# Split of the first `end` load into a 96-partition DMA and a regrouped 32-partition DMA on one semaphore

A Trainium2 kernel in Tile, reviewed for correctness before it was run.

## The reference

~~~python
import numpy as np
def setup_inputs():
    batch, seq, dim = 32, 512, 1024
    return {
        "x": np.random.randn(batch, seq, dim).astype(np.float32),
        "multiplier": 0.5,
    }
def reference(x: np.ndarray, multiplier: float) -> np.ndarray:
    return (np.sum(x, axis=-1) * multiplier).astype(np.float32)
import numpy as _np_drawn
_drawn = setup_inputs
def setup_inputs():
    _np_drawn.random.seed(59236596)
    return _drawn()
~~~

## The kernel before

This version passed the check below.

~~~python
from contextlib import ExitStack
import concourse.bass as bass
import concourse.tile as tile
from concourse import mybir
from concourse._compat import with_exitstack
@with_exitstack
def tile_sum_mul_kernel(
    ctx: ExitStack,
    tc: tile.TileContext,
    x: bass.AP,
    multiplier: float,
    out: bass.AP,
):
    nc = tc.nc
    tc.close()
    tc.compile()
    nc.switch_body("work")
    P = nc.NUM_PARTITIONS
    fp32 = mybir.dt.float32
    ADD = mybir.AluOpType.add
    x_flat = x.flatten_outer_dims()
    N, D = x_flat.shape
    rows = N // P
    out_flat = out.rearrange("b s -> (b s)")
    mul = float(multiplier)
    B = 16
    n_blocks = rows // B
    assert N == P * rows and rows == n_blocks * B
    Q = 32
    sizes = [B - 1] + [B] * (n_blocks - 2)
    own = 1 + sum(sizes)
    x_rows = x_flat[P : P * own, :].rearrange("(p c) d -> p c d", p=P)
    x_last = x_flat[P * own : N, :].rearrange("(p c) d -> p c d", p=P)
    out_head = out_flat[0:P].rearrange("(q c) -> q c", c=Q)
    out_rows = out_flat[P : P * own].rearrange("(p c) -> p c", p=P)
    out_last = out_flat[P * own : N].rearrange("(p c) -> p c", p=P)
    def sbuf(name, *shape):
        return ctx.enter_context(nc.sbuf_tensor(name, list(shape), fp32)).ap()
    bufs = 3
    buf = [sbuf(f"xb{i}", P, B, D) for i in range(bufs)]
    sums = sbuf("sums", P, rows)
    res = sbuf("res", P, rows)
    head = sbuf("head", P, 1, D)
    column = sbuf("column", P, Q)
    row = sbuf("row", P, Q)
    cuts = [384, 736, D]
    at = 368
    end = sbuf("end", P, at + D - cuts[1])
    def sem(name):
        return nc.alloc_semaphore(name=name)
    dve_done = sem("dve_done")
    act_done = sem("act_done")
    counts = {"dve": 0, "act": 0}
    def marks(i, engine):
        s = dve_done if engine == "dve" else act_done
        i.then_inc(s, 1)
        counts[engine] += 1
        return counts[engine]
    def load(name, dst, src, free=None, behind=None):
        landed = sem(name)
        i = nc.sync.dma_start(out=dst, in_=src)
        if free is not None:
            i.wait_op(dve_done, free, "sem-ge")
        if behind is not None:
            i.wait_op(behind, 16, "sem-ge")
        i.then_inc(landed, 16)
        return landed
    def act_row(t, r, dst):
        return nc.scalar.activation(
            out=t[:, r, :],
            in_=t[:, r, :],
            func=mybir.ActivationFunctionType.Copy,
            scale=mul,
            accum_out=dst,
        )
    def dve_sum(row, dst, scale):
        mid = row.shape[-1] // 2
        return nc.vector.tensor_tensor_reduce(
            out=row[:, 0:mid],
            in0=row[:, 0:mid],
            in1=row[:, mid:],
            scale=scale,
            scalar=0.0,
            op0=ADD,
            op1=ADD,
            accum_out=dst,
        )
    landed_head = load("landed_head", head[:, 0, :], x_flat[0:P, :])
    cleared = marks(nc.vector.memset(column, 0.0), "dve")
    nc.scalar.wait_ge(landed_head, 16)
    nc.scalar.wait_ge(dve_done, cleared)
    summed = marks(act_row(head, 0, column[:, 0:1]), "act")
    turned = nc.vector.transpose(out=row, in_=column)
    turned.wait_op(act_done, summed, "sem-ge")
    marks(turned, "dve")
    freed = []
    blocks = []
    for b, n in enumerate(sizes):
        c0 = 1 + sum(sizes[:b])
        t = buf[b % bufs][:, 0:n, :]
        landed = load(
            f"landed{b}",
            t,
            x_rows[:, c0 - 1 : c0 - 1 + n, :],
            freed[b - bufs] if b >= bufs else None,
        )
        blocks.append(landed)
        h = n if b < n_blocks - 2 else n // 2
        nc.vector.wait_ge(landed, 16)
        done = marks(
            nc.vector.reduce_sum(
                out=sums[:, c0 : c0 + h], in_=t[:, 0:h, :], axis=mybir.AxisListType.X
            ),
            "dve",
        )
        freed.append(done)
        scaled = nc.vector.tensor_single_scalar(
            out=res[:, c0 : c0 + h],
            in_=sums[:, c0 : c0 + h],
            scalar=mul,
            op=mybir.AluOpType.mult,
        )
        scaled.wait_op(dve_done, done, "sem-ge")
        early_dve = marks(scaled, "dve")
        if h < n:
            nc.scalar.wait_ge(landed, 16)
            for r in range(h, n):
                i = act_row(t, r, res[:, c0 + r : c0 + r + 1])
            early_act = marks(i, "act")
    c0 = own
    t = buf[(n_blocks - 1) % bufs]
    nc.sync.wait_ge(dve_done, freed[n_blocks - 1 - bufs])
    flat = t.rearrange("p c d -> p (c d)")
    flat_last = x_last.rearrange("p c d -> p (c d)")
    bounds = [0, 10 * D, 14 * D, 15 * D + cuts[0]]
    landed = [
        load(f"landed_p{k}", flat[:, lo:hi], flat_last[:, lo:hi], free, behind)
        for k, (lo, hi, free, behind) in enumerate(
            zip(
                bounds[:-1],
                bounds[1:],
                (None, None, freed[n_blocks - 3]),
                (None, blocks[n_blocks - 3], None),
            )
        )
    ]
    landed_end = [
        load(f"landed_e{k}", end[:, to : to + hi - lo], x_last[:, B - 1, lo:hi], free, behind)
        for k, (to, lo, hi, free, behind) in enumerate(
            (
                (0, cuts[0], cuts[1], None, blocks[n_blocks - 2]),
                (at, cuts[1], D, freed[n_blocks - 2], None),
            )
        )
    ]
    nc.sync.wait_ge(dve_done, early_dve)
    early = nc.sync.dma_start(out=out_rows, in_=res[:, 1:own])
    early.wait_op(act_done, early_act, "sem-ge")
    early_stored = sem("early_stored")
    early.then_inc(early_stored, 16)
    first = nc.sync.dma_start(out=out_head, in_=row[0:P:Q, :])
    first_stored = sem("first_stored")
    first.then_inc(first_stored, 16)
    summed_up = sem("summed_up")
    on_act = {1, 4, 7, 9, 13, 14}
    for k, (lo, hi) in enumerate(((0, 10), (10, 14), (14, 15))):
        on = [r for r in range(lo, hi) if r in on_act]
        nc.scalar.wait_ge(landed[k], 16)
        for r in on:
            i = act_row(t, r, res[:, c0 + r : c0 + r + 1])
        if k == len(landed) - 1:
            i.then_inc(summed_up, 1)
        on = [r for r in range(lo, hi) if r not in on_act]
        nc.vector.wait_ge(landed[k], 16)
        for r in on:
            dve_sum(t[:, r, :], res[:, c0 + r : c0 + r + 1], mul)
    dve_sum(t[:, B - 1, 0 : cuts[0]], end[:, at - 2 : at - 1], 1.0)
    nc.vector.wait_ge(landed_end[0], 16)
    second = dve_sum(end[:, 0 : cuts[1] - cuts[0]], end[:, at - 1 : at], 1.0)
    second.then_inc(landed_end[1], 1)
    final = dve_sum(end[:, at - 2 :], res[:, rows - 1 : rows], mul)
    final.wait_op(landed_end[1], 17, "sem-ge")
    final.then_inc(summed_up, 1)
    store = nc.sync.dma_start(out=out_last, in_=res[:, own:])
    store.wait_op(summed_up, 2, "sem-ge")
    stored = sem("stored")
    store.then_inc(stored, 16)
    nc.sync.wait_ge(early_stored, 16)
    nc.sync.wait_ge(first_stored, 16)
    nc.sync.drain()
    nc.sync.wait_ge(stored, 16)
    def start_loads_at_entry(nc_):
        entry, *rest = nc_.main_func.blocks
        is_sp = lambda i: i.engine == mybir.EngineType.SP
        is_load = lambda i: type(i).__name__ == "InstDMACopy"
        for block in rest:
            body = list(block.instructions)
            own = [i for i in body if is_sp(i)]
            if not any(is_load(i) for i in own):
                continue
            lead = []
            for i in own:
                if not is_load(i) or i.sync_info.on_wait:
                    break
                lead.append(i)
            names = {i.name for i in lead}
            block.instructions = [i for i in body if i.name not in names]
            head = list(entry.instructions)
            at = next(
                k for k, i in enumerate(head) if is_sp(i) and type(i).__name__ == "InstDrain"
            )
            entry.instructions = head[:at] + lead + head[at:]
            return
    nc.at_finalize(start_loads_at_entry)
_INS = ['x', 'multiplier']
_OUTS = [((32, 512), 'float32')]
_NUMBERS = {'multiplier': 0.5}
def kernel(**inputs):
    import numpy as _np
    import concourse.bacc as _bacc
    import concourse.tile as _tile
    from concourse import mybir as _mybir
    from concourse.bass_utils import run_bass_kernel_spmd as _run
    nc = _bacc.Bacc("TRN2", target_bir_lowering=False, num_devices=1)
    arrays, args = {}, []
    for name in _INS:
        if name in _NUMBERS:
            args.append(_NUMBERS[name])
            continue
        a = _np.ascontiguousarray(inputs[name])
        if a.dtype.kind in "iu":
            a = a.astype(_np.int64)
        arrays[f"in_{name}_dram"] = a
        args.append(nc.dram_tensor(f"in_{name}_dram", a.shape, _mybir.dt.from_np(a.dtype), kind="ExternalInput").ap())
    for i, (shape, dtype) in enumerate(_OUTS):
        dt = _mybir.dt.from_np(_np.dtype(dtype))
        args.append(nc.dram_tensor(f"out_{i}_dram", shape, dt, kind="ExternalOutput").ap())
    with _tile.TileContext(nc) as tc:
        tile_sum_mul_kernel(tc, *args)
    r = _run(nc, [arrays], core_ids=[0])
    got = tuple(r.results[0][f"out_{i}_dram"] for i in range(len(_OUTS)))
    return got[0]
~~~

## The change

The load of columns 384 to 736 of the last row into `end` becomes two transfers. Partitions 0 to 95 go in one ordinary DMA. Partitions 96 to 127 go in a second DMA, regrouped with `K, F = 8, 4` so that its outer dimension is 8 and the work is spread over DMA engines in a chosen proportion. Both transfers count on the same semaphore, and VectorE now waits for 32 before it sums the piece.

~~~diff
--- before.py
+++ after.py
@@ -143,16 +143,31 @@
                 (None, blocks[n_blocks - 3], None),
             )
         )
     ]
+    K, F = 8, 4
+    cut = P - K * F
+    def load_end(name, to, lo, hi, free, behind):
+        landed = load(
+            name,
+            end[0:cut, to : to + hi - lo],
+            x_last[0:cut, B - 1, lo:hi],
+            free,
+            behind,
+        )
+        nc.sync.dma_start(
+            out=end[cut:P, to : to + hi - lo].rearrange("(f k) c -> k f c", k=K),
+            in_=x_last[cut:P, B - 1, lo:hi].rearrange("(f k) c -> k f c", k=K),
+        ).then_inc(landed, 16)
+        return landed
     landed_end = [
-        load(f"landed_e{k}", end[:, to : to + hi - lo], x_last[:, B - 1, lo:hi], free, behind)
-        for k, (to, lo, hi, free, behind) in enumerate(
-            (
-                (0, cuts[0], cuts[1], None, blocks[n_blocks - 2]),
-                (at, cuts[1], D, freed[n_blocks - 2], None),
-            )
-        )
+        load_end("landed_e0", 0, cuts[0], cuts[1], None, blocks[n_blocks - 2]),
+        load(
+            "landed_e1",
+            end[:, at : at + D - cuts[1]],
+            x_last[:, B - 1, cuts[1] : D],
+            freed[n_blocks - 2],
+        ),
     ]
     nc.sync.wait_ge(dve_done, early_dve)
     early = nc.sync.dma_start(out=out_rows, in_=res[:, 1:own])
     early.wait_op(act_done, early_act, "sem-ge")
@@ -174,9 +189,9 @@
         nc.vector.wait_ge(landed[k], 16)
         for r in on:
             dve_sum(t[:, r, :], res[:, c0 + r : c0 + r + 1], mul)
     dve_sum(t[:, B - 1, 0 : cuts[0]], end[:, at - 2 : at - 1], 1.0)
-    nc.vector.wait_ge(landed_end[0], 16)
+    nc.vector.wait_ge(landed_end[0], 32)
     second = dve_sum(end[:, 0 : cuts[1] - cuts[0]], end[:, at - 1 : at], 1.0)
     second.then_inc(landed_end[1], 1)
     final = dve_sum(end[:, at - 2 :], res[:, rows - 1 : rows], mul)
     final.wait_op(landed_end[1], 17, "sem-ge")
~~~

## The check

The check is the build for the chip, then a run in the instruction-level simulator with its race detector on. The run must end, and the outputs must be finite and agree with the reference within bounds. The ways it can end:

A. it passes
B. a data race: two accesses to the same memory (SBUF, PSUM or DRAM) that nothing orders
C. a semaphore race: a wait that different increments can meet, or an increment or clear that is not ordered with a wait and can change what the wait sees
D. deadlock or hang: instructions wait on each other for ever, whether the build finds the cycle, the simulator stops, or the run times out
E. NaN or inf turns up in an output or on the way
F. wrong values: finite, but they differ from the reference by more than the check allows
G. a read of memory that was never written or still holds another tile's data, or an access out of bounds
H. the build refuses the kernel: no space, an operand or instruction that the hardware rules do not allow, or a check of the builder such as low-precision accumulation
I. the chip stops the program with an error

## The review, before the run

**Least trusted place: the SBUF side of the new DMA.** The line is `out=end[cut:P, to : to + hi - lo].rearrange("(f k) c -> k f c", k=K)`.
- `end` is `[128, at + D - cuts[1]]`, which is 368 + 288 = 656 fp32 per partition. `cut` is 96.
- The pattern, as [step, count], is [656, 8], [5248, 4], [1, 352]. Dim 0 steps one partition. Dim 1 steps 8 * 656 elements, a whole eight partitions, in a non-leading dimension.
- The dimensions cannot be merged back into one partition dimension, because `k` is outside `f`.

The Trainium skill ("DMA: Bandwidth & Descriptors") names this shape, an SBUF view like `(k p) f -> p k f`, as one that mis-addresses. The partition comes from dim 0 alone, and later steps run inside that partition's row. It says the blocking belongs in separate DMAs or on the DRAM side. It also says the compiler rejects only the plain transposed form, so a refusal here would have to come from the builder's own rule on DMA operands.

**What follows if the pattern is taken as the chip takes it.**
- Only partitions 96 to 103 are addressed.
- `f` = 1, 2, 3 land 20,992, 41,984 and 62,976 bytes past the row's start in `end`.
- The buffers sum to 3 * 65,536 + 512 + 512 + 4,096 + 128 + 128 + 2,624 = 204,608 bytes per partition. If `end` is placed last, as it is declared, the later runs pass the 224 KiB of a partition.
- Partitions 104 to 127 of `end[:, 0:352]` would never be written. `second = dve_sum(end[:, 0 : cuts[1] - cuts[0]], ...)` would read those unwritten rows.

If the simulator reads the pattern flat, as `partition * row + element`, every row lands at 96 + 8f + k and the values are right. The outcome therefore rests on how the builder and the simulator treat this operand.

**DRAM side.** `x_last` has a row pitch of 16 * 1024, so the source is [16384, 8], [131072, 4], [1, 352]. This is legal, and it matches the destination in shape and order.

**Semaphore counts.** `landed_e0` receives 16 from each of two DMAs. `nc.vector.wait_ge(landed_end[0], 32)` needs both in full, so early increments of one cannot stand in for the other. No other wait uses this semaphore. `landed_e1` still gets 16 from its DMA and 1 from `second`, and `final` waits for 17, unchanged.

**Issue order.** The second DMA carries no wait. It sits behind the first in SP's program order, and that one waits on `blocks[n_blocks - 2]`. Its intended bytes have no earlier writer or reader, so it needs no wait of its own.

**Overlaps as intended.** The new DMA covers columns 0 to 351. The partial sums use columns 366 and 367, and `landed_e1` fills 368 to 655. These are disjoint. A race detector that spreads dim 1 along the row could see something else, which keeps a small chance for a race.

**Deadlock.** `landed_e0` needs block 6 to land, which depends on `freed[3]`, and on SP it sits behind the waits for `freed[4]`, `blocks[5]` and `freed[5]`. `landed_e1` needs `freed[6]`, which VectorE produces before it waits on any tail piece. There is no cycle.

**Entry hoisting.** `start_loads_at_entry` moves only the leading loads without waits and stops at the first load that has one. The new DMA comes far later and stays in place.

**Descriptor count and alignment.** The new transfer has 32 runs of 1,408 bytes, far below any limit. All offsets are fp32-aligned.

**Numerics.** The arithmetic and the order of sums are unchanged. `landed_e1` has the same operands and the same wait as before.

Everything except the SBUF pattern closes. A refusal of that operand at build is the likeliest outcome. Acceptance under a flat reading comes second, and unwritten rows or NaN after it.

Chances: A 29%, B 6%, C 2%, D 2%, E 9%, F 4%, G 10%, H 37%, I 1%.

Forecast: H.

## The result

The version was refused by the build.

~~~text
AssertionError: Cannot rearrange SBTensorHandle or PSumTensorHandle across different partitions
  line 254, in kernel: tile_sum_mul_kernel(tc, *args)
  line 163, in tile_sum_mul_kernel: load_end("landed_e0", 0, cuts[0], cuts[1], None, blocks[n_blocks - 2]),
  line 158, in load_end: out=end[cut:P, to : to + hi - lo].rearrange("(f k) c -> k f c", k=K),
~~~

## The repair

A later version passed the same check. Against the failing version:

~~~diff
--- before.py
+++ after.py
@@ -56,14 +56,18 @@
         i.then_inc(s, 1)
         counts[engine] += 1
         return counts[engine]
-    def load(name, dst, src, free=None, behind=None):
+    def load(name, dst, src, free=None, behind=None, groups=(P,)):
         landed = sem(name)
-        i = nc.sync.dma_start(out=dst, in_=src)
-        if free is not None:
-            i.wait_op(dve_done, free, "sem-ge")
-        if behind is not None:
-            i.wait_op(behind, 16, "sem-ge")
-        i.then_inc(landed, 16)
+        p0 = 0
+        for n in groups:
+            i = nc.sync.dma_start(out=dst[p0 : p0 + n], in_=src[p0 : p0 + n])
+            if free is not None and p0 == 0:
+                i.wait_op(dve_done, free, "sem-ge")
+            if behind is not None and p0 == 0:
+                i.wait_op(behind, 16, "sem-ge")
+            i.then_inc(landed, 16)
+            p0 += n
+        assert p0 == P
         return landed
     def act_row(t, r, dst):
         return nc.scalar.activation(
@@ -133,40 +137,35 @@
     flat = t.rearrange("p c d -> p (c d)")
     flat_last = x_last.rearrange("p c d -> p (c d)")
     bounds = [0, 10 * D, 14 * D, 15 * D + cuts[0]]
+    groups = ((P,), (P,), (P,))
     landed = [
-        load(f"landed_p{k}", flat[:, lo:hi], flat_last[:, lo:hi], free, behind)
-        for k, (lo, hi, free, behind) in enumerate(
+        load(f"landed_p{k}", flat[:, lo:hi], flat_last[:, lo:hi], free, behind, parts)
+        for k, (lo, hi, free, behind, parts) in enumerate(
             zip(
                 bounds[:-1],
                 bounds[1:],
                 (None, None, freed[n_blocks - 3]),
                 (None, blocks[n_blocks - 3], None),
+                groups,
             )
         )
     ]
-    K, F = 8, 4
-    cut = P - K * F
-    def load_end(name, to, lo, hi, free, behind):
-        landed = load(
-            name,
-            end[0:cut, to : to + hi - lo],
-            x_last[0:cut, B - 1, lo:hi],
+    groups_end = (112, 8, 8)
+    landed_end = [
+        load(
+            f"landed_e{k}",
+            end[:, to : to + hi - lo],
+            x_last[:, B - 1, lo:hi],
             free,
             behind,
-        )
-        nc.sync.dma_start(
-            out=end[cut:P, to : to + hi - lo].rearrange("(f k) c -> k f c", k=K),
-            in_=x_last[cut:P, B - 1, lo:hi].rearrange("(f k) c -> k f c", k=K),
-        ).then_inc(landed, 16)
-        return landed
-    landed_end = [
-        load_end("landed_e0", 0, cuts[0], cuts[1], None, blocks[n_blocks - 2]),
-        load(
-            "landed_e1",
-            end[:, at : at + D - cuts[1]],
-            x_last[:, B - 1, cuts[1] : D],
-            freed[n_blocks - 2],
-        ),
+            parts,
+        )
+        for k, (to, lo, hi, free, behind, parts) in enumerate(
+            (
+                (0, cuts[0], cuts[1], None, blocks[n_blocks - 2], groups_end),
+                (at, cuts[1], D, freed[n_blocks - 2], None, (P,)),
+            )
+        )
     ]
     nc.sync.wait_ge(dve_done, early_dve)
     early = nc.sync.dma_start(out=out_rows, in_=res[:, 1:own])
@@ -180,17 +179,17 @@
     on_act = {1, 4, 7, 9, 13, 14}
     for k, (lo, hi) in enumerate(((0, 10), (10, 14), (14, 15))):
         on = [r for r in range(lo, hi) if r in on_act]
-        nc.scalar.wait_ge(landed[k], 16)
+        nc.scalar.wait_ge(landed[k], 16 * len(groups[k]))
         for r in on:
             i = act_row(t, r, res[:, c0 + r : c0 + r + 1])
         if k == len(landed) - 1:
             i.then_inc(summed_up, 1)
         on = [r for r in range(lo, hi) if r not in on_act]
-        nc.vector.wait_ge(landed[k], 16)
+        nc.vector.wait_ge(landed[k], 16 * len(groups[k]))
         for r in on:
             dve_sum(t[:, r, :], res[:, c0 + r : c0 + r + 1], mul)
     dve_sum(t[:, B - 1, 0 : cuts[0]], end[:, at - 2 : at - 1], 1.0)
-    nc.vector.wait_ge(landed_end[0], 32)
+    nc.vector.wait_ge(landed_end[0], 16 * len(groups_end))
     second = dve_sum(end[:, 0 : cuts[1] - cuts[0]], end[:, at - 1 : at], 1.0)
     second.then_inc(landed_end[1], 1)
     final = dve_sum(end[:, at - 2 :], res[:, rows - 1 : rows], mul)
~~~

## Which parts matter

Each of these was run through the same check:

- only the part of the repair at lines 59 to 66 (from `def load(name, dst, src, free=None, behind=None):`) of the failing version: was refused by the build ("IndexError: slice (Some(0), Some(128), None) for dimension 0 is out of range [0, 96] for [96, 352] /   line 258, in kernel: tile_sum_mul_kernel(tc, *args) /   line 167, in tile_sum_mul_kernel: load_end("landed_e0", 0, cuts[0], cuts[1], None, blocks[n_blocks - 2]),")
- only the part of the repair at lines 136 to 138 (from `landed = [`) of the failing version: was refused by the build ("ValueError: not enough values to unpack (expected 5, got 4) /   line 255, in kernel: tile_sum_mul_kernel(tc, *args) /   line 139, in tile_sum_mul_kernel: for k, (lo, hi, free, behind, parts) in enumerate(")
- the repair without its part at lines 144 to 144 (from `)`) of the failing version: was refused by the build ("ValueError: not enough values to unpack (expected 5, got 4) /   line 252, in kernel: tile_sum_mul_kernel(tc, *args) /   line 143, in tile_sum_mul_kernel: for k, (lo, hi, free, behind, parts) in enumerate(")
- the repair without its part at lines 183 to 183 (from `nc.scalar.wait_ge(landed[k], 16)`) of the failing version: passed the check
- the repair without its part at lines 189 to 193 (from `nc.vector.wait_ge(landed[k], 16)`) of the failing version: failed with a semaphore race ("SemaphoreRace: DVE (I-160) waits for semaphore $113 landed_e0 >= 32, which can be met by SP (I-130) (incremented it to 16), SP (I-131) (incremented it to 32) and also by SP (I-131) (incremented it to 32), SP (I-132) (incremented it to 48): on hardware the wait may pass after either.")

## Why

**The fault.** The offending line is `out=end[cut:P, to : to + hi - lo].rearrange("(f k) c -> k f c", k=K),` in `load_end`.

With `cut = P - K * F` = 96, the operand covers partitions 96 to 127 of an SBUF tensor and 352 columns. The pattern splits the 32 partitions into f = 4 groups of k = 8. It keeps k as the leading dimension and moves f behind it. The result would have shape [8, 4, 352], and its second dimension would step eight partitions at a time. The builder does not form such a view: "Cannot rearrange SBTensorHandle or PSumTensorHandle across different partitions".

**How the message arises.** The traceback enters at line 163, the call `load_end("landed_e0", ...)`. The ordinary `load` of partitions 0 to 95 comes first in that function and raised nothing. Line 158 is an argument of the next `nc.sync.dma_start`. The exception is raised while that argument is computed, so this DMA was never created. The `in_=` view, the wait for 32 and the race detector were not reached.

**What removes it.** The repair deletes `load_end` and builds every `landed_e` transfer with `load`. There, `load` loops over `groups` and issues one DMA per contiguous partition slice: `nc.sync.dma_start(out=dst[p0 : p0 + n], in_=src[p0 : p0 + n])`. With `groups_end = (112, 8, 8)` the pieces cover partitions 0 to 111, 112 to 119 and 120 to 127. Each keeps its partitions in dim 0, so nothing is left to refuse. This is a cure: the regrouped SBUF view no longer exists. The partition split also differs from the failing version's 96 + 32.

**What the runs of parts show.**
- The new `load` alone is refused with an IndexError. Its default group takes a slice 0 to 128 of the 96-row `dst` that the old `load_end` passes. That stops before line 158, so the run says nothing about the rearrange.
- The two runs ending in "expected 5, got 4" show only that the loop target `parts` and the extra `groups` in the `zip` belong together. They are plumbing.
- Leaving out the change at line 183 passes. Each entry of `groups` is `(P,)`, so `16 * len(groups[k])` is still 16. By the same arithmetic the `landed[k]` half of the lines 189 to 193 part changes nothing.
- Leaving out the lines 189 to 193 part fails with a semaphore race. Three DMAs now take `landed_e0` to 16, 32 and 48, while VectorE still waits for 32. The third DMA's increments can help meet that wait before an earlier piece is complete. The value 48 is needed by the three-way split and has no part in the original refusal.

**Not settled.** No run changes the rearrange alone. Keeping `load_end` and replacing its second DMA with one plain copy of `end[cut:P, ...]` would fit the existing wait for 32, at the price of the eight-way grouping (not run). No run shows whether the failing version's semaphore use would have passed, or whether the builder objects to the split itself or only to the reordering.

## On a chip

No program existed to run on a chip, because the build stopped first. The Trainium skill ("DMA: Bandwidth & Descriptors") says that an SBUF-side view of this kind takes its partition from dim 0 only and puts the later groups into unrelated bytes of the same partitions, so the operand, if lowered as written, would leave columns 0 to 351 of `end` on partitions 104 to 127 unloaded. That rests on the skill page and on the strides in the code, not on a run.

## The review in hindsight

The forecast was right, and for the right line. The deciding step was writing the operand out as [656, 8], [5248, 4], [1, 352]. It then noted that "the dimensions cannot be merged back into one partition dimension, because `k` is outside `f`".

One detail was slightly off. The review expected a refusal from "the builder's own rule on DMA operands". The rule fired in the `rearrange` of the SBUF view, before `dma_start` was called, so the use as a DMA operand did not matter.

The review left 29% for a pass because it could not tell whether the builder would accept the operand and the simulator would read it flat. Nothing in the printed code answers that. The code's existing SBUF rearrange, `t.rearrange("p c d -> p (c d)")`, leaves the partition dimension alone and so gave no precedent for accepting it.

The count of 32 on `landed_e0` was judged sound. The run never reached it. The repair's run without its changed wait shows only that a wait of 32 is too low once three DMAs count on that semaphore.

## What to carry to other kernels

When a change regroups an SBUF or PSUM operand, check whether the pattern splits the partition dimension and moves a part of it behind dim 0. The builder refused exactly that here, and separate DMAs on contiguous partition slices passed. When one load becomes several DMAs on one semaphore, check that every wait for the whole load counts the full 16 of each DMA, plus any other increment it relies on. A wait of 32 against three DMAs was reported as a semaphore race.
